# A change to a kernel

A Trainium2 kernel in Tile. Each change is traced through the code before it is run; then its result is given, and at the end why.

## The inputs

From the reference program:

~~~python
D_MODEL = 2048
BATCH = 1
SEQ = 256
DEPTH = 2
N_A_LAYERS = DEPTH // 2
N_B_LAYERS = DEPTH - N_A_LAYERS
CHUNK = 128
A_EXPAND = 2
A_WIDTH = A_EXPAND * D_MODEL
A_GROUPS = 8
A_GROUP_DIM = A_WIDTH // A_GROUPS
B_HEADS = 16
B_HEAD_DIM = D_MODEL // B_HEADS
B_WIDTH = B_HEADS * B_HEAD_DIM
Q_BLOCK = 128
DN_ALPHA = (2.0 * DEPTH) ** 0.25
DN_BETA = (8.0 * DEPTH) ** -0.25
LN_EPS = 1e-5
kernel_name = "yoco_gmlp_stickbreaking_deepnorm"
_drawn_inputs = setup_inputs
def setup_inputs(seed: int = 0) -> dict:
    key = jax.random.key(seed)
    ks = jax.random.split(key, 16)
    f32 = jnp.float32
    x = jax.random.normal(ks[0], (BATCH, SEQ, D_MODEL), f32)
    a_w_in = jax.random.normal(ks[1], (N_A_LAYERS, D_MODEL, 3 * A_WIDTH), f32) * D_MODEL ** -0.5
    a_b_in = 0.02 * jax.random.normal(ks[2], (N_A_LAYERS, 3 * A_WIDTH), f32)
    a_vln_g = 1.0 + 0.02 * jax.random.normal(ks[3], (N_A_LAYERS, A_WIDTH), f32)
    a_vln_b = 0.02 * jax.random.normal(ks[4], (N_A_LAYERS, A_WIDTH), f32)
    a_w_s = jax.random.normal(ks[5], (N_A_LAYERS, A_GROUPS, CHUNK, CHUNK), f32) * CHUNK ** -0.5
    a_b_s = 1.0 + 0.02 * jax.random.normal(ks[6], (N_A_LAYERS, A_GROUPS, CHUNK), f32)
    a_w_out = jax.random.normal(ks[7], (N_A_LAYERS, A_WIDTH, D_MODEL), f32) * (A_WIDTH ** -0.5 * DN_BETA)
    kv_w = jax.random.normal(ks[8], (D_MODEL, 2 * B_WIDTH), f32) * D_MODEL ** -0.5
    b_w_in = jax.random.normal(ks[9], (N_B_LAYERS, D_MODEL, 2 * B_WIDTH), f32) * D_MODEL ** -0.5
    b_w_out = jax.random.normal(ks[10], (N_B_LAYERS, B_WIDTH, D_MODEL), f32) * (B_WIDTH ** -0.5 * DN_BETA)
    ln_g = 1.0 + 0.02 * jax.random.normal(ks[11], (DEPTH, D_MODEL), f32)
    ln_b = 0.02 * jax.random.normal(ks[12], (DEPTH, D_MODEL), f32)
    return {"x": x, "a_w_in": a_w_in, "a_b_in": a_b_in, "a_vln_g": a_vln_g, "a_vln_b": a_vln_b,
            "a_w_s": a_w_s, "a_b_s": a_b_s, "a_w_out": a_w_out, "kv_w": kv_w,
            "b_w_in": b_w_in, "b_w_out": b_w_out, "ln_g": ln_g, "ln_b": ln_b}
def setup_inputs(seed=0):
    import zlib
    import numpy as np
    out = dict(_drawn_inputs(seed))
    spreads = {}
    factors = {'a_b_in': 8.0, 'a_vln_g': 8.0, 'a_vln_b': 8.0, 'a_b_s': 8.0}
    for name, (base, spread) in spreads.items():
        noise = np.random.default_rng([zlib.crc32(name.encode()), seed]).standard_normal(out[name].shape)
        drawn = base * np.exp(spread * noise) if base else spread * noise
        out[name] = __import__('jax').numpy.asarray(drawn.astype(out[name].dtype))
    for name, factor in factors.items():
        out[name] = (out[name] * factor).astype(out[name].dtype)
    return out
~~~

## The kernel

This version passes the check below.

~~~python
from contextlib import ExitStack
from itertools import zip_longest
import concourse.bass as bass
import concourse.tile as tile
from concourse import mybir
from concourse.masks import make_identity
from concourse._compat import with_exitstack
F32 = mybir.dt.float32
F32R = mybir.dt.float32r
AF = mybir.ActivationFunctionType
ALU = mybir.AluOpType
PSUM = bass.MemoryType.PSUM
P = 128
D = 2048
S = 256
NTOK = S // P
AW = 4096
G = 8
NT = 512
KD = D // P
KA = AW // P
HEADS = 16
HPT = NT // P
ALPHA = 4.0 ** 0.25
EPS = 1e-5
SCALE = float(P) ** -0.5
CK = 2
WB = 5
HPINS = {6: (0, 1)}
TAIL = 7
HEAD = 7
ACT_M = (1, 3)
PINS = {4: (0, 1), 5: (2, 3)}
WARM = 5
@with_exitstack
def trunk_kernel(ctx, tc, x, xT, w_in, b_in, vln_g, vln_b, w_sT, b_sT, w_out, kv_w, bw_in, bw_out, ln_g, ln_b, ln_gT, ln_bT, out):
    nc = tc.nc
    lead = ctx.enter_context(tc.tile_pool(name="lead", bufs=1))
    wraw = ctx.enter_context(tc.tile_pool(name="wraw", bufs=4))
    wspl = ctx.enter_context(tc.tile_pool(name="wspl", bufs=WB))
    big = ctx.enter_context(tc.tile_pool(name="big", bufs=26))
    bcp = ctx.enter_context(tc.tile_pool(name="bcp", bufs=3))
    const = ctx.enter_context(tc.tile_pool(name="const", bufs=1))
    small = ctx.enter_context(tc.tile_pool(name="small", bufs=4))
    ps_acc = ctx.enter_context(tc.tile_pool(name="ps_acc", bufs=4, space=PSUM))
    ps_aux = ctx.enter_context(tc.tile_pool(name="ps_aux", bufs=4, space=PSUM))
    uid = [0]
    def nm(s):
        uid[0] += 1
        return f"{s}_{uid[0]}"
    def big_tile(shape, dt, s):
        return big.tile(shape, dt, tag="big", name=nm(s))
    def aux(s):
        return ps_aux.tile([P, NT], F32, tag="aux", name=nm(s))
    last_w = []
    def bcast(row, q=nc.gpsimd, after=None):
        t = bcp.tile([P, NT], F32, tag="bc", name=nm("bc"))
        d = q.dma_start(t, row.partition_broadcast(P))
        if after:
            order(after, d)
        return t
    def split(hi, lo, src):
        h = nc.scalar.copy(hi, src)
        return h, nc.vector.tensor_tensor(out=lo, in0=src, in1=hi.bitcast(F32), op=ALU.subtract)
    def order(*ins):
        for a, b in zip(ins, ins[1:]):
            tc.add_manual_dep(b.ins, a.ins.name,
                              mybir.DependencyInfo(mybir.DependencyClass.NoSync, mybir.DependencyReason.DATA),
                              reason="issue order")
    def mm3(acc, ah, al, bh, bl, start, stop, **kw):
        first = nc.tensor.matmul(acc, lhsT=ah, rhs=bh, start=start, stop=False, **kw)
        nc.tensor.matmul(acc, lhsT=ah, rhs=bl, start=False, stop=False, **kw)
        nc.tensor.matmul(acc, lhsT=al, rhs=bh, start=False, stop=stop, **kw)
        return first
    lead.tile([P, P - P // 4], F32, name="pad")
    xTh = lead.tile([P, KD, S], F32R, name="xTh")
    xTl = lead.tile([P, KD, S], F32R, name="xTl")
    ident = lead.tile([P, P], F32, name="ident")
    ntri = lead.tile([P, P], F32R, name="ntri")
    nones = lead.tile([P, P], F32R, name="nones")
    tri_f = lead.tile([P, P], F32, name="tri_f")
    make_identity(nc, ident)
    zrow = big_tile([P, 512], F32, "zrow")
    nc.vector.memset(zrow, 0.0)
    eps_t = const.tile([P, 1], F32, name="eps_t")
    nc.vector.memset(eps_t, EPS)
    lut = small.tile([P, 1], F32, tag="lut", name="lut", bufs=1)
    nc.scalar.activation(lut, eps_t, AF.Gelu_apprx_tanh)
    wz = big_tile([P, 512], F32R, "wz")
    nc.vector.tensor_copy(wz, zrow)
    warm = aux("warm")
    for i in range(WARM):
        nc.tensor.matmul(warm[:, 0:512], lhsT=wz[:, 0:P], rhs=wz, start=(i == 0), stop=(i == WARM - 1))
    def load_chunk(wv, c, col0, spill=False, ahead=None):
        r = wraw.tile([P, CK, NT], F32, tag="raw", name=nm("raw"))
        src = wv[:, c * CK : (c + 1) * CK, col0 : col0 + NT]
        if not ahead:
            last_w[:] = [nc.sync.dma_start(r, src)]
        if spill:
            wh, wl = big_tile([P, CK, NT], F32R, "wh"), big_tile([P, CK, NT], F32R, "wl")
        else:
            wh = wspl.tile([P, CK, NT], F32R, tag="wh", name=nm("wh"))
            wl = wspl.tile([P, CK, NT], F32R, tag="wl", name=nm("wl"))
        if ahead:
            steps = []
            for j in range(CK):
                x_split = ahead(j - CK)
                nc.sync.dma_start(r[:, j, :], src[:, j, :])
                steps += [split(wh[:, j, :], wl[:, j, :], r[:, j, :]), x_split]
            for engine in zip(*steps):
                order(*engine)
        else:
            split(wh, wl, r)
        return wh, wl
    def gemm(w, col0, nk, stat, evac, tail=0, head=0, ahead=None, halves=False, cuts=1, after=None):
        w_ = NT // cuts
        accs = [ps_acc.tile([P, w_ if tok else NT], F32, tag="acc", name=nm("acc")) for tok in range(NTOK)]
        wv = w.rearrange("(k p) n -> p k n", p=P)
        nch = nk // CK
        wh, wl = [None] * nch, [None] * nch
        def load(c):
            halve = halves and c == 0
            if ahead and not halve:
                ahead(c)
            wh[c], wl[c] = load_chunk(wv, c, col0, spill=nch - tail <= c < nch - WB or c < head - WB, ahead=ahead if halve else None)
        full = [(slice(0, NT), accs[0])], [(slice(0, w_), accs[1])]
        for i in range(1, cuts):
            full[1].append((slice(i * w_, (i + 1) * w_), ps_aux.tile([P, w_], F32, tag="aux", name=nm("acc"))))
        def use(c, toks, pieces=full):
            first = None
            for j in range(CK):
                k = c * CK + j
                sh, sl = stat(k)
                for tok in toks:
                    ts = slice(tok * P, (tok + 1) * P)
                    for cs, acc in pieces[tok]:
                        m = mm3(acc, sh[:, ts], sl[:, ts], wh[c][:, j, cs], wl[c][:, j, cs],
                                start=(k == 0), stop=(k == nk - 1))
                        first = first or m
            return first
        both = list(range(NTOK))
        for c in range(head):
            if c < head - WB:
                load(c)
            else:
                with tc.issue_after(after[0][0] if c < 6 else after[1][0]):
                    load(c)
            first = use(c, [0])
            for m in HPINS.get(c, ()):
                order(after[1][1][m], first)
        for c in range(head):
            use(c, [1])
        for c in range(head, nch - tail):
            load(c)
            use(c, both)
        for c in range(nch - tail, nch):
            load(c)
            use(c, [0])
        if tail:
            pins = evac(0, accs[0]) or {}
            for cs, acc in full[1]:
                for c in range(nch - tail, nch):
                    first = use(c, [1], (None, [(cs, acc)]))
                    for t in pins.get(c - (nch - tail), ()):
                        order(t, first)
                evac(1, acc, cs)
        else:
            for tok in both:
                evac(tok, accs[tok])
    def rsqrt_var(mv, s, fill=None):
        ve = small.tile([P, 1], F32, tag="ve", name=nm("ve"))
        nc.vector.tensor_scalar(out=ve, in0=mv[:, 1:2], scalar1=EPS, scalar2=None, op0=ALU.add)
        sd = small.tile([P, 1], F32, tag="sd", name=nm("sd"))
        nc.scalar.activation(sd, ve, AF.Sqrt)
        y0 = small.tile([P, 1], F32, tag="y0", name=nm("y0"))
        fillers = fill() if fill else []
        chain = [nc.vector.reciprocal(y0, sd)]
        t = small.tile([P, 1], F32, tag="nt", name=nm("nt"))
        chain.append(nc.vector.tensor_scalar(out=t, in0=y0, scalar1=y0, scalar2=ve, op0=ALU.mult, op1=ALU.mult))
        t2 = small.tile([P, 1], F32, tag="nt2", name=nm("nt2"))
        chain.append(nc.vector.tensor_scalar(out=t2, in0=t, scalar1=-0.5, scalar2=1.5, op0=ALU.mult, op1=ALU.add))
        y1 = small.tile([P, 1], F32, tag="y1", name=nm(s))
        chain.append(nc.vector.tensor_tensor(out=y1, in0=y0, in1=t2, op=ALU.mult))
        order(*[i for pair in zip_longest(fillers, chain) for i in pair if i is not None])
        return y1, chain[-1]
    def aggregate(stats, s, fill=None):
        mv = small.tile([P, 2], F32, tag="mv", name=nm("mv"))
        nc.vector.bn_aggr(mv, stats)
        return mv, *rsqrt_var(mv, s, fill and (lambda: fill(mv)))
    def ln_apply(dst, src, mv, rstd, g, b):
        nc.vector.scalar_tensor_tensor(out=dst, in0=src, scalar=mv[:, 0:1], in1=g, op0=ALU.subtract, op1=ALU.mult)
        nc.vector.scalar_tensor_tensor(out=dst, in0=dst, scalar=rstd, in1=b, op0=ALU.mult, op1=ALU.add)
    xTv = xT.rearrange("(k p) t -> p k t", p=P)
    def load_xT(a, b, q):
        xr = big_tile([P, b - a, S], F32, "xTr")
        q.dma_start(xr, xTv[:, a:b, :])
        for i in range(a, b, 2):
            e = min(i + 2, b)
            done = split(xTh[:, i:e, :], xTl[:, i:e, :], xr[:, i - a : e - a, :])
        return done
    def xstat(k):
        return xTh[:, k, :], xTl[:, k, :]
    def x_ahead(c):
        if c < 0:
            return load_xT(c + CK, c + CK + 1, nc.scalar)
        else:
            load_xT(c * CK, (c + 1) * CK, nc.sync)
    vt = []
    vstats = const.tile([P, NTOK, G, 6], F32, name="vstats")
    for n in range(G):
        v = big_tile([P, NTOK, NT], F32, "v")
        vt.append(v)
        bias = []
        def ahead(c, n=n, bias=bias):
            if n == 0 and c < 0:
                return x_ahead(c)
            if n == 0:
                x_ahead(c)
            if c == 5:
                bias.append(bcast(b_in[AW + n * NT : AW + (n + 1) * NT], nc.sync, after=last_w[0]))
        def evac_v(tok, acc, v=v, bias=bias, n=n):
            nc.vector.tensor_tensor(out=v[:, tok, :], in0=acc, in1=bias[0], op=ALU.add)
            nc.scalar.activation(v[:, tok, :], v[:, tok, :], AF.Gelu_apprx_tanh)
            nc.vector.bn_stats(vstats[:, tok, n, :], v[:, tok, :])
        gemm(w_in, AW + n * NT, KD, xstat, evac_v, ahead=ahead, halves=n == 0)
    wsh = big_tile([P, G, P], F32R, "wsh")
    wsl = big_tile([P, G, P], F32R, "wsl")
    wsr = big_tile([P, G, P], F32, "wsr")
    nc.sync.dma_start(wsr, w_sT.rearrange("g s t -> s g t"))
    nc.gpsimd.affine_select(out=wsr, in_=wsr, pattern=[[0, G], [1, P]], base=0, channel_multiplier=-1,
                            compare_op=ALU.is_ge, fill=0.0)
    split(wsh, wsl, wsr)
    bs = const.tile([P, G], F32, name="bs")
    nc.sync.dma_start(bs, b_sT)
    vmv, vrs = [], []
    for tok in range(NTOK):
        m, r, _ = aggregate(vstats[:, tok, :, :], f"vrs{tok}")
        m2 = const.tile([P, 2], F32, name=f"vmv{tok}")
        r2 = const.tile([P, 1], F32, name=f"vrstd{tok}")
        nc.vector.tensor_copy(m2, m)
        nc.vector.tensor_copy(r2, r)
        vmv.append(m2)
        vrs.append(r2)
    zTh, zTl = [], []
    for n in range(G):
        gam = bcast(vln_g[n * NT : (n + 1) * NT])
        bet = bcast(vln_b[n * NT : (n + 1) * NT])
        v = vt[n]
        vh = big_tile([P, NTOK, NT], F32R, "vh")
        vl = big_tile([P, NTOK, NT], F32R, "vl")
        for tok in range(NTOK):
            ln_apply(v[:, tok, :], v[:, tok, :], vmv[tok], vrs[tok], gam, bet)
            split(vh[:, tok, :], vl[:, tok, :], v[:, tok, :])
        u = big_tile([P, NTOK, NT], F32, "u")
        ubias = bcast(b_in[n * NT : (n + 1) * NT])
        gt = big_tile([P, NTOK, NT], F32, "g")
        gbias = bcast(b_in[2 * AW + n * NT : 2 * AW + (n + 1) * NT])
        u_last = n % 2 == 1
        def gate(tok, gt=gt, u=u):
            nc.vector.tensor_tensor(out=gt[:, tok, :], in0=gt[:, tok, :], in1=u[:, tok, :], op=ALU.mult)
        def evac_u(tok, acc, u=u, bias=ubias, vh=vh, vl=vl, n=n, last=u_last):
            nc.vector.tensor_tensor(out=u[:, tok, :], in0=acc, in1=bias, op=ALU.add)
            nc.scalar.activation(u[:, tok, :], u[:, tok, :], AF.Gelu_apprx_tanh)
            mp = aux("mix")
            mm3(mp, wsh[:, n, :], wsl[:, n, :], vh[:, tok, :], vl[:, tok, :], True, True)
            nc.vector.scalar_tensor_tensor(out=u[:, tok, :], in0=mp, scalar=bs[:, n : n + 1], in1=u[:, tok, :],
                                           op0=ALU.add, op1=ALU.mult)
            if last:
                gate(tok)
        def evac_g(tok, acc, gt=gt, bias=gbias, last=not u_last):
            nc.vector.tensor_tensor(out=gt[:, tok, :], in0=acc, in1=bias, op=ALU.add)
            nc.scalar.activation(gt[:, tok, :], gt[:, tok, :], AF.Silu)
            if last:
                gate(tok)
        parts = [(n * NT, evac_u), (2 * AW + n * NT, evac_g)]
        for col0, evac in parts[::-1] if u_last else parts:
            gemm(w_in, col0, KD, xstat, evac)
        zh = big_tile([P, HPT, S], F32R, "zh")
        zl = big_tile([P, HPT, S], F32R, "zl")
        zTh.append(zh)
        zTl.append(zl)
        for half in range(2):
            tp = aux("ztp")
            for kk in range(2):
                for tok in range(NTOK):
                    c = (2 * half + kk) * P
                    nc.tensor.transpose(out=tp[:, (kk * NTOK + tok) * P : (kk * NTOK + tok + 1) * P],
                                        in_=gt[:, tok, c : c + P], identity=ident)
            hs = slice(2 * half, 2 * half + 2)
            split(zh[:, hs, :], zl[:, hs, :], tp.rearrange("p (k t) -> p k t", k=2))
    def residual_gemm(w, nk, stat, rt, layer, finish, fill=None, cuts=1):
        groups = 3 + cuts
        stats = [small.tile([P, groups, 6], F32, tag=f"st{tok}{cuts}", name=nm("st"), bufs=1) for tok in range(NTOK)]
        gb = []
        for n in range(4):
            last = n == 3
            def evac(tok, acc, cs=slice(0, NT), n=n, last=last):
                r = rt[n][:, tok, cs]
                with tc.high_priority():
                    nc.vector.scalar_tensor_tensor(out=r, in0=r, scalar=ALPHA, in1=acc, op0=ALU.mult, op1=ALU.add)
                    if last and cuts > 1 and tok == 0:
                        for i in range(cuts):
                            nc.vector.bn_stats(stats[tok][:, n + i, :], rt[n][:, tok, i * NT // cuts : (i + 1) * NT // cuts])
                    else:
                        nc.vector.bn_stats(stats[tok][:, n + cs.start * cuts // NT, :], r)
                    if last and cs.stop == NT:
                        mv, rstd, ins = aggregate(stats[tok], "lrs", fill and (lambda mv: fill(tok, mv, gb)))
                        return finish(tok, mv, rstd, gb, ins)
            if last:
                for m in range(4):
                    cs = slice(m * NT, (m + 1) * NT)
                    lt = big_tile([P, 2, NT], F32, "lgb")
                    g, b = lt[:, 0, :], lt[:, 1, :]
                    nc.gpsimd.dma_start(g, ln_g[layer, cs].partition_broadcast(P))
                    nc.gpsimd.dma_start(b, ln_b[layer, cs].partition_broadcast(P))
                    gb.append((g, b))
            gemm(w, n * NT, nk, stat, evac, tail=TAIL if last else 0, cuts=cuts if last else 1)
        return gb
    xv = x.rearrange("(c p) n -> p c n", p=P)
    rt = []
    for n in range(4):
        r = big_tile([P, NTOK, NT], F32, "r")
        nc.gpsimd.dma_start(r, xv[:, :, n * NT : (n + 1) * NT])
        rt.append(r)
    gT = const.tile([P, KD], F32, name="gT")
    bT = const.tile([P, KD], F32, name="bT")
    nc.gpsimd.dma_start(gT, ln_gT)
    nc.gpsimd.dma_start(bT, ln_bT)
    anchor = []
    def center(tok, mv, gb, m):
        r = rt[m][:, tok, :]
        return nc.vector.scalar_tensor_tensor(out=r, in0=r, scalar=mv[:, 0:1], in1=gb[m][0], op0=ALU.subtract, op1=ALU.mult)
    def fill1(tok, mv, gb):
        return [center(tok, mv, gb, m) for m in range(1)]
    def finish1(tok, mv, rstd, gb, ins):
        last = []
        anchor.append((ins.ins, last))
        for m in range(4):
            r = rt[m][:, tok, :]
            g, b = gb[m]
            with tc.issue_after(ins.ins):
                if m in ACT_M:
                    nc.vector.tensor_scalar(out=r, in0=r, scalar1=mv[:, 0:1], scalar2=rstd, op0=ALU.subtract, op1=ALU.mult)
                else:
                    if m >= 1:
                        center(tok, mv, gb, m)
                    nc.vector.scalar_tensor_tensor(out=r, in0=r, scalar=rstd, in1=b, op0=ALU.mult, op1=ALU.add)
            tp = aux("xtp")
            for kk in range(4):
                c = slice(kk * P, (kk + 1) * P)
                t = nc.tensor.transpose(out=tp[:, c], in_=r[:, c], identity=ident)
            last.append(t)
            if m in ACT_M:
                xf = bcp.tile([P, NT], F32, tag="bc", name=nm("xf"))
                for kk in range(4):
                    c, k = slice(kk * P, (kk + 1) * P), 4 * m + kk
                    nc.scalar.activation(xf[:, c], tp[:, c], AF.Identity, scale=gT[:, k : k + 1], bias=bT[:, k : k + 1])
                tp = xf
            ks, ts = slice(4 * m, 4 * m + 4), slice(tok * P, (tok + 1) * P)
            split(xTh[:, ks, ts], xTl[:, ks, ts], tp.rearrange("p (k t) -> p k t", k=4))
        return {c: [last[m] for m in ms] for c, ms in PINS.items()}
    def zstat(k):
        return zTh[k // HPT][:, k % HPT, :], zTl[k // HPT][:, k % HPT, :]
    gb0 = residual_gemm(w_out, KA, zstat, rt, 0, finish1, fill=fill1)
    nc.vector.memset(tri_f, -1.0)
    nc.vector.tensor_copy(nones, tri_f)
    nc.gpsimd.affine_select(out=tri_f, in_=tri_f, pattern=[[-1, P]], base=0, channel_multiplier=1,
                            compare_op=ALU.is_ge, fill=0.0)
    nc.vector.tensor_copy(ntri, tri_f)
    SC = S + P
    CUMSUM = {3: 0, 5: 1}
    def padded(s):
        t = big_tile([P, 2, NT], F32R, s)
        nc.vector.tensor_copy(t[:, :, 0:P], zero)
        return t
    zero = big_tile([P, 2, P], F32, "zero")
    nc.vector.memset(zero, 0.0)
    def scratch(s, w):
        return bcp.tile([P, 2, w], F32, tag="bc", name=nm(s))
    def diag(t):
        for h in range(2):
            d = t[:, h, 0:S].rearrange("p (c w) -> p c w", w=P)
            nc.gpsimd.affine_select(out=d, in_=d, pattern=[[0, 2], [1, P]], base=-1, channel_multiplier=-1,
                                    compare_op=ALU.is_ge, fill=0.0)
    sps, wts = [], []
    kw = dict(skip_group_check=True)
    def gemm_T(w, col0, evac, hook=None):
        accs = [ps_acc.tile([P, NT], F32, tag="acc", name=nm("acc")) for _ in range(2)]
        wv = w.rearrange("(k p) n -> p k n", p=P)
        for c in range(KD // CK):
            wh, wl = load_chunk(wv, c, col0)
            first = None
            for i in range(HPT):
                o = accs[i // 2][:, (i % 2) * S : (i % 2 + 1) * S]
                for j in range(CK):
                    k = c * CK + j
                    cs = slice(i * P, (i + 1) * P)
                    m = mm3(o, wh[:, j, cs], wl[:, j, cs], xTh[:, k, :], xTl[:, k, :],
                            start=(k == 0 and i % 2 == 0), stop=(k == KD - 1), **kw)
                    first = first or m
            if hook:
                hook(c, first)
        for i in range(2):
            evac(slice(2 * i, 2 * i + 2), accs[i].rearrange("p (h t) -> p h t", h=2))
    def scores(i, qT, kT):
        (qh, ql), (kh, kl) = qT, kT
        zps = []
        sp = scratch("sp", SC)
        for hh in range(2):
            h = 2 * i + hh
            zp = aux("zp")
            mm3(zp[:, 0:S], kh[:, h, P:S], kl[:, h, P:S], qh[:, h, :], ql[:, h, :], True, False, **kw)
            mm3(zp[:, S : 2 * S], kh[:, h, 0:P], kl[:, h, 0:P], qh[:, h, :], ql[:, h, :], False, False, **kw)
            nc.scalar.activation(sp[:, hh, :], zp[:, P:NT], AF.Abs)
            zps.append(zp)
        nc.scalar.activation(sp, sp, AF.Exp, scale=-1.0)
        nc.scalar.activation(sp, sp, AF.Ln, bias=1.0)
        for hh in range(2):
            nc.vector.scalar_tensor_tensor(out=sp[:, hh, :], in0=zps[hh][:, P:NT], scalar=0.0, in1=sp[:, hh, :],
                                           op0=ALU.max, op1=ALU.add)
        diag(sp)
        return zps, sp
    def weights(zps, sp, i, after):
        sph, spl = sps
        split(sph[:, :, P:NT], spl[:, :, P:NT], sp)
        w = scratch("w", SC)
        for hh, zp in enumerate(zps):
            for s_ in (sph, spl):
                m = nc.tensor.matmul(zp[:, P:NT], lhsT=ntri, rhs=s_[:, hh, P:NT], start=False, stop=False, **kw)
                order(after, m)
            for s_ in (sph, spl):
                m = nc.tensor.matmul(zp[:, S : 2 * S], lhsT=nones, rhs=s_[:, hh, 0:S], start=False, stop=s_ is spl, **kw)
                order(after, m)
            nc.scalar.activation(w[:, hh, :], zp[:, P:NT], AF.Exp)
        diag(w)
        split(wts[i][0][:, :, P:NT], wts[i][1][:, :, P:NT], w)
    def weighted(i, v, sg, z2h, z2l):
        vh, vl = v
        wh, wl = wts[i]
        op = aux("op")
        for hh in range(2):
            h = 2 * i + hh
            hs = slice(h * P, (h + 1) * P)
            o = op[:, hh * S : (hh + 1) * S]
            mm3(o, vh[:, 0, hs], vl[:, 0, hs], wh[:, hh, S:NT], wl[:, hh, S:NT], hh == 0, False, **kw)
            mm3(o, vh[:, 1, hs], vl[:, 1, hs], wh[:, hh, 0:S], wl[:, hh, 0:S], False, hh == 1, **kw)
        z2 = scratch("z2", S)
        i2 = slice(2 * i, 2 * i + 2)
        nc.vector.tensor_tensor(out=z2, in0=op.rearrange("p (h t) -> p h t", h=2), in1=sg[:, i2, :], op=ALU.mult)
        split(z2h[:, i2, :], z2l[:, i2, :], z2)
    z2s = []
    for j in range(4):
        v = big_tile([P, NTOK, NT], F32R, "avh"), big_tile([P, NTOK, NT], F32R, "avl")
        gemm(kv_w, D + j * NT, KD, xstat, lambda tok, acc, v=v: split(v[0][:, tok, :], v[1][:, tok, :], acc),
             head=HEAD if j == 0 else 0, after=anchor)
        if j == 0:
            sps += [padded("sph"), padded("spl")]
            wts += [(padded("wth"), padded("wtl")) for _ in range(HPT // 2)]
        kT = big_tile([P, HPT, S], F32R, "kTh"), big_tile([P, HPT, S], F32R, "kTl")
        gemm_T(kv_w, j * NT, lambda i, acc, kT=kT: split(kT[0][:, i, :], kT[1][:, i, :], acc))
        qT = big_tile([P, HPT, S], F32R, "qTh"), big_tile([P, HPT, S], F32R, "qTl")
        def evac_q(i, acc, qT=qT):
            h, l = qT[0][:, i, :], qT[1][:, i, :]
            nc.scalar.mul(h, acc, SCALE)
            nc.vector.scalar_tensor_tensor(out=l, in0=acc, scalar=SCALE, in1=h.bitcast(F32), op0=ALU.mult, op1=ALU.subtract)
        gemm_T(bw_in, j * NT, evac_q)
        if j == 0:
            for m in ACT_M:
                (g, b), r = gb0[m], rt[m]
                for t, op in ((g, ALU.mult), (b, ALU.add)):
                    nc.vector.tensor_tensor(out=r, in0=r, in1=t.unsqueeze(1).to_broadcast([P, NTOK, NT]), op=op)
        pre = nc.scalar.preload_act_table_set("natural_log_exp_and_others")
        tc.keep_in_program_order(pre)
        zz = [scores(i, qT, kT) for i in range(HPT // 2)]
        def hook(c, first, zz=zz):
            if c in CUMSUM:
                weights(*zz[CUMSUM[c]], CUMSUM[c], first)
        sg = big_tile([P, HPT, S], F32, "sg")
        gemm_T(bw_in, D + j * NT, lambda i, acc, sg=sg: nc.scalar.activation(sg[:, i, :], acc, AF.Silu), hook)
        z2h, z2l = big_tile([P, HPT, S], F32R, "z2h"), big_tile([P, HPT, S], F32R, "z2l")
        z2s.append((z2h, z2l))
        for i in range(HPT // 2):
            weighted(i, v, sg, z2h, z2l)
    def z2stat(k):
        h, l = z2s[k // HPT]
        return h[:, k % HPT, :], l[:, k % HPT, :]
    ov = out.rearrange("(c p) n -> p c n", p=P)
    def fill2(tok, mv, gb):
        return [center(tok, mv, gb, m) for m in range(3)]
    def finish2(tok, mv, rstd, gb, ins):
        steps = [ins]
        for m in range(4):
            r, b = rt[m][:, tok, :], gb[m][1]
            w_ = NT // 2 if m == 3 else NT
            for c in range(0, NT, w_):
                cs = slice(c, c + w_)
                steps.append(nc.vector.scalar_tensor_tensor(out=r[:, cs], in0=r[:, cs], scalar=rstd, in1=b[:, cs],
                                                            op0=ALU.mult, op1=ALU.add))
                nc.sync.dma_start(ov[:, tok, m * NT + c : m * NT + c + w_], r[:, cs])
            if m + 3 < 4:
                steps.append(center(tok, mv, gb, m + 3))
        order(*steps)
    residual_gemm(bw_out, KD, z2stat, rt, 1, finish2, fill=fill2, cuts=2)
_INS = ["x", "xT", "w_in", "b_in", "vln_g", "vln_b", "w_sT", "b_sT", "w_out", "kv_w", "bw_in", "bw_out", "ln_g", "ln_b", "ln_gT", "ln_bT"]
def kernel(x, a_w_in, a_b_in, a_vln_g, a_vln_b, a_w_s, a_b_s, a_w_out, kv_w, b_w_in, b_w_out, ln_g, ln_b):
    import numpy as np
    import concourse.bacc as bacc
    from concourse.bass_utils import run_bass_kernel_spmd
    c = np.ascontiguousarray
    x = np.asarray(x)
    arrays = {
        "x": c(x[0]),
        "xT": c(x[0].T),
        "w_in": c(a_w_in[0]),
        "b_in": c(a_b_in[0]),
        "vln_g": c(a_vln_g[0]),
        "vln_b": c(a_vln_b[0]),
        "w_sT": c(np.asarray(a_w_s)[0].transpose(0, 2, 1)),
        "b_sT": c(np.asarray(a_b_s)[0].T),
        "w_out": c(a_w_out[0]),
        "kv_w": c(kv_w),
        "bw_in": c(b_w_in[0]),
        "bw_out": c(b_w_out[0]),
        "ln_g": c(ln_g),
        "ln_b": c(ln_b),
        "ln_gT": c(np.asarray(ln_g)[0].reshape(KD, P).T),
        "ln_bT": c(np.asarray(ln_b)[0].reshape(KD, P).T),
    }
    nc = bacc.Bacc("TRN2", target_bir_lowering=False, num_devices=1)
    args = [nc.dram_tensor(f"in_{n}", arrays[n].shape, mybir.dt.from_np(arrays[n].dtype), kind="ExternalInput").ap()
            for n in _INS]
    args.append(nc.dram_tensor("out_0", (S, D), F32, kind="ExternalOutput").ap())
    with tile.TileContext(nc, schedule_with_timeline_sim=True) as tc:
        trunk_kernel(tc, *args)
    r = run_bass_kernel_spmd(nc, [{f"in_{n}": arrays[n] for n in _INS}], core_ids=[0])
    return r.results[0]["out_0"].reshape(1, S, D)
~~~

## The check

Each version is built for the chip and then run in the instruction-level simulator with its race detector on. The run must end, and the outputs must be finite and agree with the reference within bounds. A version can fail by a data race, a semaphore race, a deadlock, NaN or inf, wrong values, a read of memory that it has not written, or a refusal by the build. The simulator fills memory that was never written with NaN and refuses most reads of bytes that still belong to an earlier tile. Tile gives a tile its slot at its first write; tiles of one tag take their slots in the order in which the code first writes them, while other ready work may be reordered; a deadlock over slots is found when the kernel is built.

## Change 1, to the kernel above

~~~diff
--- before.py
+++ after.py
@@ -32,18 +32,23 @@
 ACT_M = (1, 3)
 PINS = {4: (0, 1), 5: (2, 3)}
 WARM = 5
+NP = 2
+def plan(nk, tail=0):
+    each = (nk - 2 * NP) // CK
+    one = ["P1", "Q5", "P2", 1, "P6", 1, "P7", 1, 1, "Q3"] + [1] * (each - 4)
+    zero = [0, "Q4"] + [0] * (each - tail - 1)
+    return one + zero
 @with_exitstack
 def trunk_kernel(ctx, tc, x, xT, w_in, b_in, vln_g, vln_b, w_sT, b_sT, w_out, kv_w, bw_in, bw_out, ln_g, ln_b, ln_gT, ln_bT, out):
     nc = tc.nc
     lead = ctx.enter_context(tc.tile_pool(name="lead", bufs=1))
-    wraw = ctx.enter_context(tc.tile_pool(name="wraw", bufs=4))
+    wraw = ctx.enter_context(tc.tile_pool(name="wraw", bufs=5))
     wspl = ctx.enter_context(tc.tile_pool(name="wspl", bufs=WB))
-    big = ctx.enter_context(tc.tile_pool(name="big", bufs=26))
+    big = ctx.enter_context(tc.tile_pool(name="big", bufs=25))
     bcp = ctx.enter_context(tc.tile_pool(name="bcp", bufs=3))
     const = ctx.enter_context(tc.tile_pool(name="const", bufs=1))
     small = ctx.enter_context(tc.tile_pool(name="small", bufs=4))
-    ps_acc = ctx.enter_context(tc.tile_pool(name="ps_acc", bufs=4, space=PSUM))
-    ps_aux = ctx.enter_context(tc.tile_pool(name="ps_aux", bufs=4, space=PSUM))
+    ps = ctx.enter_context(tc.tile_pool(name="ps", bufs=8, space=PSUM))
     uid = [0]
     def nm(s):
         uid[0] += 1
@@ -51,7 +56,7 @@
     def big_tile(shape, dt, s):
         return big.tile(shape, dt, tag="big", name=nm(s))
     def aux(s):
-        return ps_aux.tile([P, NT], F32, tag="aux", name=nm(s))
+        return ps.tile([P, NT], F32, tag="ps", name=nm(s))
     last_w = []
     def bcast(row, q=nc.gpsimd, after=None):
         t = bcp.tile([P, NT], F32, tag="bc", name=nm("bc"))
@@ -114,7 +119,7 @@
         return wh, wl
     def gemm(w, col0, nk, stat, evac, tail=0, head=0, ahead=None, halves=False, cuts=1, after=None):
         w_ = NT // cuts
-        accs = [ps_acc.tile([P, w_ if tok else NT], F32, tag="acc", name=nm("acc")) for tok in range(NTOK)]
+        accs = [ps.tile([P, w_ if tok else NT], F32, tag="ps", name=nm("acc")) for tok in range(NTOK)]
         wv = w.rearrange("(k p) n -> p k n", p=P)
         nch = nk // CK
         wh, wl = [None] * nch, [None] * nch
@@ -125,7 +130,7 @@
             wh[c], wl[c] = load_chunk(wv, c, col0, spill=nch - tail <= c < nch - WB or c < head - WB, ahead=ahead if halve else None)
         full = [(slice(0, NT), accs[0])], [(slice(0, w_), accs[1])]
         for i in range(1, cuts):
-            full[1].append((slice(i * w_, (i + 1) * w_), ps_aux.tile([P, w_], F32, tag="aux", name=nm("acc"))))
+            full[1].append((slice(i * w_, (i + 1) * w_), ps.tile([P, w_], F32, tag="ps", name=nm("acc"))))
         def use(c, toks, pieces=full):
             first = None
             for j in range(CK):
@@ -167,6 +172,119 @@
         else:
             for tok in both:
                 evac(tok, accs[tok])
+    kw = dict(skip_group_check=True)
+    def a_forms(h, l, p):
+        raw = big_tile([P, 2 * p, S], F32, "ar")
+        nc.vector.tensor_tensor(out=raw, in0=h.bitcast(F32), in1=l.bitcast(F32), op=ALU.add)
+        a11, a21, a12, a22 = [raw[:, k * p : (k + 1) * p, t * P : (t + 1) * P] for k in range(2) for t in range(2)]
+        f = big_tile([P, 4, p, P], F32, "af")
+        fh, fl = big_tile([P, 4, p, P], F32R, "afh"), big_tile([P, 4, p, P], F32R, "afl")
+        for i, (a, b, op) in enumerate([(a21, a22, ALU.subtract), (f[:, 0], a11, ALU.subtract),
+                                        (a11, a21, ALU.subtract), (a12, f[:, 1], ALU.add)]):
+            nc.vector.tensor_tensor(out=f[:, i], in0=a, in1=b, op=op)
+        split(fh, fl, f)
+        return fh, fl
+    def block(w, cols, nk, stat, forms, p, plan, snap, final, tail=0, before_tail=None):
+        wv = w.rearrange("(k p) n -> p k n", p=P)
+        b = [None] * 4
+        def bank(i):
+            if b[i] is None:
+                b[i] = ps.tile([P, NT], F32, tag="ps", name=nm("acc"))
+                return b[i], True
+            return b[i], False
+        def load(k, half, keep=False):
+            r = big_tile([P, CK, NT], F32, "sraw") if keep else wraw.tile([P, CK, NT], F32, tag="raw", name=nm("raw"))
+            nc.sync.dma_start(r[:, 0:p, :], wv[:, k : k + p, cols[half] : cols[half] + NT])
+            return r[:, 0:p, :]
+        def add(dst, src):
+            nc.vector.tensor_tensor(out=dst, in0=dst, in1=src, op=ALU.add)
+        raw = {}
+        def product(i, src, a):
+            wh = wspl.tile([P, CK, NT], F32R, tag="wh", name=nm("wh"))
+            wl = wspl.tile([P, CK, NT], F32R, tag="wl", name=nm("wl"))
+            split(wh[:, 0:p, :], wl[:, 0:p, :], src)
+            acc, new = bank(i)
+            for j in range(p):
+                ah, al = a(j)
+                mm3(acc, ah, al, wh[:, j, :], wl[:, j, :], new and j == 0, j == p - 1, **kw)
+            return acc
+        def quarter(k0, tok):
+            def a(j):
+                return tuple(t[:, tok * P : (tok + 1) * P] for t in stat(k0 + j))
+            return a
+        def form(i):
+            return lambda j: (forms[0][:, i, j, :], forms[1][:, i, j, :])
+        def P1():
+            raw["x"], raw["y"], raw["z"] = load(0, 0, keep=True), load(0, 1), load(p, 1)
+            snap("P1", product(1, raw["x"], quarter(0, 0)))
+            add(raw["x"], raw["y"])
+        def Q5():
+            snap("Q5", product(2, raw["x"], form(0)))
+            add(raw["x"], raw["z"])
+            add(raw["y"], raw["z"])
+        def P2():
+            raw["w"] = load(p, 0)
+            product(0, raw["w"], quarter(p, 0))
+        def P6():
+            snap("P6", product(1, raw["x"], form(1)))
+            add(raw["x"], raw["w"])
+        def P7():
+            snap("P7", product(1, raw["y"], form(2)))
+        def Q3():
+            product(2, raw["z"], form(3))
+        def Q4():
+            product(1, raw["x"], quarter(p, 1))
+        steps = dict(P1=P1, Q5=Q5, P2=P2, P6=P6, P7=P7, Q3=Q3, Q4=Q4)
+        left = {h: [2 * p + c * CK for c in range((nk - 2 * p) // CK)] for h in (0, 1)}
+        def use(half, k0, wh, wl, toks):
+            first = None
+            for j in range(CK):
+                k = k0 + j
+                sh, sl = stat(k)
+                for tok in toks:
+                    ts = slice(tok * P, (tok + 1) * P)
+                    acc, new = bank(2 * half + tok)
+                    m = mm3(acc, sh[:, ts], sl[:, ts], wh[:, j, :], wl[:, j, :], new, k == nk - 1, **kw)
+                    first = first or m
+            return first
+        for s in plan:
+            if isinstance(s, str):
+                steps[s]()
+                continue
+            k = left[s].pop(0)
+            wh, wl = load_chunk(wv, k // CK, cols[s])
+            use(s, k, wh, wl, (1, 0) if s else (0, 1))
+            if not left[s]:
+                for tok in range(NTOK):
+                    final(tok, s, b[2 * s + tok])
+        if tail:
+            before_tail()
+            late = []
+            for i, k in enumerate(left[0]):
+                late.append((k, *load_chunk(wv, k // CK, cols[0], spill=i < len(left[0]) - WB)))
+                use(0, *late[-1], (0,))
+            pins = final(0, 0, b[0]) or {}
+            for i, chunk in enumerate(late):
+                first = use(0, *chunk, (1,))
+                for t in pins.get(i, ()):
+                    order(t, first)
+            final(1, 0, b[1])
+        assert len(left[0]) == tail and not left[1]
+    def bias_block(w, cols, nk, stat, forms, p, plan, bias, dst, then):
+        def snap(name, acc):
+            tok, half = dict(P1=(0, 0), Q5=(1, 1), P6=(0, 1), P7=(1, 1))[name]
+            d = dst(tok, half)
+            if name == "P7":
+                nc.vector.tensor_tensor(out=d, in0=d, in1=acc, op=ALU.subtract)
+            elif name == "P6":
+                nc.vector.tensor_tensor(out=d, in0=bias[half], in1=acc, op=ALU.subtract)
+            else:
+                nc.vector.tensor_tensor(out=d, in0=acc, in1=bias[half], op=ALU.add)
+        def final(tok, half, acc):
+            d = dst(tok, half)
+            nc.vector.tensor_tensor(out=d, in0=acc, in1=bias[half] if (tok, half) == (1, 0) else d, op=ALU.add)
+            then(tok, half)
+        block(w, cols, nk, stat, forms, p, plan, snap, final)
     def rsqrt_var(mv, s, fill=None):
         ve = small.tile([P, 1], F32, tag="ve", name=nm("ve"))
         nc.vector.tensor_scalar(out=ve, in0=mv[:, 1:2], scalar1=EPS, scalar2=None, op0=ALU.add)
@@ -205,9 +323,14 @@
             return load_xT(c + CK, c + CK + 1, nc.scalar)
         else:
             load_xT(c * CK, (c + 1) * CK, nc.sync)
+    def pair_bias(*cols):
+        t = big_tile([P, 2, NT], F32, "pb")
+        for i, c in enumerate(cols):
+            nc.gpsimd.dma_start(t[:, i, :], b_in[c : c + NT].partition_broadcast(P))
+        return [t[:, i, :] for i in range(2)]
     vt = []
     vstats = const.tile([P, NTOK, G, 6], F32, name="vstats")
-    for n in range(G):
+    for n in range(2):
         v = big_tile([P, NTOK, NT], F32, "v")
         vt.append(v)
         bias = []
@@ -223,6 +346,17 @@
             nc.scalar.activation(v[:, tok, :], v[:, tok, :], AF.Gelu_apprx_tanh)
             nc.vector.bn_stats(vstats[:, tok, n, :], v[:, tok, :])
         gemm(w_in, AW + n * NT, KD, xstat, evac_v, ahead=ahead, halves=n == 0)
+    xforms = a_forms(xTh[:, 0 : 2 * NP, :], xTl[:, 0 : 2 * NP, :], NP)
+    for n in range(2, G, 2):
+        pair = [big_tile([P, NTOK, NT], F32, "v") for _ in range(2)]
+        vt += pair
+        bias = pair_bias(AW + (n + 1) * NT, AW + n * NT)
+        def v_then(tok, half, pair=pair, n=n):
+            d = pair[1 - half][:, tok, :]
+            nc.scalar.activation(d, d, AF.Gelu_apprx_tanh)
+            nc.vector.bn_stats(vstats[:, tok, n + 1 - half, :], d)
+        bias_block(w_in, (AW + (n + 1) * NT, AW + n * NT), KD, xstat, xforms, NP, plan(KD), bias,
+                   lambda tok, half, pair=pair: pair[1 - half][:, tok, :], v_then)
     wsh = big_tile([P, G, P], F32R, "wsh")
     wsl = big_tile([P, G, P], F32R, "wsl")
     wsr = big_tile([P, G, P], F32, "wsr")
@@ -252,29 +386,20 @@
             ln_apply(v[:, tok, :], v[:, tok, :], vmv[tok], vrs[tok], gam, bet)
             split(vh[:, tok, :], vl[:, tok, :], v[:, tok, :])
         u = big_tile([P, NTOK, NT], F32, "u")
-        ubias = bcast(b_in[n * NT : (n + 1) * NT])
         gt = big_tile([P, NTOK, NT], F32, "g")
-        gbias = bcast(b_in[2 * AW + n * NT : 2 * AW + (n + 1) * NT])
-        u_last = n % 2 == 1
-        def gate(tok, gt=gt, u=u):
-            nc.vector.tensor_tensor(out=gt[:, tok, :], in0=gt[:, tok, :], in1=u[:, tok, :], op=ALU.mult)
-        def evac_u(tok, acc, u=u, bias=ubias, vh=vh, vl=vl, n=n, last=u_last):
-            nc.vector.tensor_tensor(out=u[:, tok, :], in0=acc, in1=bias, op=ALU.add)
-            nc.scalar.activation(u[:, tok, :], u[:, tok, :], AF.Gelu_apprx_tanh)
-            mp = aux("mix")
-            mm3(mp, wsh[:, n, :], wsl[:, n, :], vh[:, tok, :], vl[:, tok, :], True, True)
-            nc.vector.scalar_tensor_tensor(out=u[:, tok, :], in0=mp, scalar=bs[:, n : n + 1], in1=u[:, tok, :],
-                                           op0=ALU.add, op1=ALU.mult)
-            if last:
-                gate(tok)
-        def evac_g(tok, acc, gt=gt, bias=gbias, last=not u_last):
-            nc.vector.tensor_tensor(out=gt[:, tok, :], in0=acc, in1=bias, op=ALU.add)
-            nc.scalar.activation(gt[:, tok, :], gt[:, tok, :], AF.Silu)
-            if last:
-                gate(tok)
-        parts = [(n * NT, evac_u), (2 * AW + n * NT, evac_g)]
-        for col0, evac in parts[::-1] if u_last else parts:
-            gemm(w_in, col0, KD, xstat, evac)
+        cols = (2 * AW + n * NT, n * NT)
+        def ug_then(tok, half, gt=gt, u=u, vh=vh, vl=vl, n=n):
+            if half:
+                nc.scalar.activation(u[:, tok, :], u[:, tok, :], AF.Gelu_apprx_tanh)
+                mp = aux("mix")
+                mm3(mp, wsh[:, n, :], wsl[:, n, :], vh[:, tok, :], vl[:, tok, :], True, True)
+                nc.vector.scalar_tensor_tensor(out=u[:, tok, :], in0=mp, scalar=bs[:, n : n + 1], in1=u[:, tok, :],
+                                               op0=ALU.add, op1=ALU.mult)
+            else:
+                nc.scalar.activation(gt[:, tok, :], gt[:, tok, :], AF.Silu)
+                nc.vector.tensor_tensor(out=gt[:, tok, :], in0=gt[:, tok, :], in1=u[:, tok, :], op=ALU.mult)
+        bias_block(w_in, cols, KD, xstat, xforms, NP, plan(KD), pair_bias(*cols),
+                   lambda tok, half, gt=gt, u=u: (gt, u)[half][:, tok, :], ug_then)
         zh = big_tile([P, HPT, S], F32R, "zh")
         zl = big_tile([P, HPT, S], F32R, "zl")
         zTh.append(zh)
@@ -288,16 +413,36 @@
                                         in_=gt[:, tok, c : c + P], identity=ident)
             hs = slice(2 * half, 2 * half + 2)
             split(zh[:, hs, :], zl[:, hs, :], tp.rearrange("p (k t) -> p k t", k=2))
-    def residual_gemm(w, nk, stat, rt, layer, finish, fill=None, cuts=1):
+    def residual_gemm(w, nk, stat, forms, rt, layer, finish, fill=None, cuts=1):
         groups = 3 + cuts
         stats = [small.tile([P, groups, 6], F32, tag=f"st{tok}{cuts}", name=nm("st"), bufs=1) for tok in range(NTOK)]
-        gb = []
+        gb, evacs = [], []
+        def load_gb():
+            for m in range(4):
+                cs = slice(m * NT, (m + 1) * NT)
+                lt = big_tile([P, 2, NT], F32, "lgb")
+                g, b = lt[:, 0, :], lt[:, 1, :]
+                nc.gpsimd.dma_start(g, ln_g[layer, cs].partition_broadcast(P))
+                nc.gpsimd.dma_start(b, ln_b[layer, cs].partition_broadcast(P))
+                gb.append((g, b))
+        def snap(name, acc, n):
+            tok, half = dict(P1=(0, 0), Q5=(1, 1), P6=(0, 1), P7=(1, 1))[name]
+            r = rt[n + 1 - half][:, tok, :]
+            if name == "P7":
+                nc.vector.tensor_tensor(out=r, in0=r, in1=acc, op=ALU.subtract)
+            else:
+                nc.vector.scalar_tensor_tensor(out=r, in0=r, scalar=ALPHA, in1=acc, op0=ALU.mult,
+                                               op1=ALU.subtract if name == "P6" else ALU.add)
         for n in range(4):
             last = n == 3
-            def evac(tok, acc, cs=slice(0, NT), n=n, last=last):
+            paired = n < 2 or cuts == 1
+            def evac(tok, acc, cs=slice(0, NT), n=n, last=last, paired=paired):
                 r = rt[n][:, tok, cs]
                 with tc.high_priority():
-                    nc.vector.scalar_tensor_tensor(out=r, in0=r, scalar=ALPHA, in1=acc, op0=ALU.mult, op1=ALU.add)
+                    if paired and (tok, n % 2) != (1, 1):
+                        nc.vector.tensor_tensor(out=r, in0=r, in1=acc, op=ALU.add)
+                    else:
+                        nc.vector.scalar_tensor_tensor(out=r, in0=r, scalar=ALPHA, in1=acc, op0=ALU.mult, op1=ALU.add)
                     if last and cuts > 1 and tok == 0:
                         for i in range(cuts):
                             nc.vector.bn_stats(stats[tok][:, n + i, :], rt[n][:, tok, i * NT // cuts : (i + 1) * NT // cuts])
@@ -306,15 +451,17 @@
                     if last and cs.stop == NT:
                         mv, rstd, ins = aggregate(stats[tok], "lrs", fill and (lambda mv: fill(tok, mv, gb)))
                         return finish(tok, mv, rstd, gb, ins)
-            if last:
-                for m in range(4):
-                    cs = slice(m * NT, (m + 1) * NT)
-                    lt = big_tile([P, 2, NT], F32, "lgb")
-                    g, b = lt[:, 0, :], lt[:, 1, :]
-                    nc.gpsimd.dma_start(g, ln_g[layer, cs].partition_broadcast(P))
-                    nc.gpsimd.dma_start(b, ln_b[layer, cs].partition_broadcast(P))
-                    gb.append((g, b))
-            gemm(w, n * NT, nk, stat, evac, tail=TAIL if last else 0, cuts=cuts if last else 1)
+            if not paired:
+                if last:
+                    load_gb()
+                gemm(w, n * NT, nk, stat, evac, tail=TAIL if last else 0, cuts=cuts if last else 1)
+            elif n % 2:
+                ends = evacs.pop(), evac
+                block(w, (n * NT, (n - 1) * NT), nk, stat, forms, NP, plan(nk, TAIL if last else 0),
+                      lambda name, acc, n=n: snap(name, acc, n - 1),
+                      lambda tok, half, acc, ends=ends: ends[1 - half](tok, acc), tail=TAIL if last else 0, before_tail=load_gb)
+            else:
+                evacs.append(evac)
         return gb
     xv = x.rearrange("(c p) n -> p c n", p=P)
     rt = []
@@ -361,7 +508,8 @@
         return {c: [last[m] for m in ms] for c, ms in PINS.items()}
     def zstat(k):
         return zTh[k // HPT][:, k % HPT, :], zTl[k // HPT][:, k % HPT, :]
-    gb0 = residual_gemm(w_out, KA, zstat, rt, 0, finish1, fill=fill1)
+    zforms = a_forms(zTh[0], zTl[0], NP)
+    gb0 = residual_gemm(w_out, KA, zstat, zforms, rt, 0, finish1, fill=fill1)
     nc.vector.memset(tri_f, -1.0)
     nc.vector.tensor_copy(nones, tri_f)
     nc.gpsimd.affine_select(out=tri_f, in_=tri_f, pattern=[[-1, P]], base=0, channel_multiplier=1,
@@ -383,9 +531,8 @@
             nc.gpsimd.affine_select(out=d, in_=d, pattern=[[0, 2], [1, P]], base=-1, channel_multiplier=-1,
                                     compare_op=ALU.is_ge, fill=0.0)
     sps, wts = [], []
-    kw = dict(skip_group_check=True)
     def gemm_T(w, col0, evac, hook=None):
-        accs = [ps_acc.tile([P, NT], F32, tag="acc", name=nm("acc")) for _ in range(2)]
+        accs = [ps.tile([P, NT], F32, tag="ps", name=nm("acc")) for _ in range(2)]
         wv = w.rearrange("(k p) n -> p k n", p=P)
         for c in range(KD // CK):
             wh, wl = load_chunk(wv, c, col0)
@@ -481,6 +628,8 @@
         z2s.append((z2h, z2l))
         for i in range(HPT // 2):
             weighted(i, v, sg, z2h, z2l)
+        if j == 0:
+            z2forms = a_forms(z2h, z2l, NP)
     def z2stat(k):
         h, l = z2s[k // HPT]
         return h[:, k % HPT, :], l[:, k % HPT, :]
@@ -500,7 +649,7 @@
             if m + 3 < 4:
                 steps.append(center(tok, mv, gb, m + 3))
         order(*steps)
-    residual_gemm(bw_out, KD, z2stat, rt, 1, finish2, fill=fill2, cuts=2)
+    residual_gemm(bw_out, KD, z2stat, z2forms, rt, 1, finish2, fill=fill2, cuts=2)
 _INS = ["x", "xT", "w_in", "b_in", "vln_g", "vln_b", "w_sT", "b_sT", "w_out", "kv_w", "bw_in", "bw_out", "ln_g", "ln_b", "ln_gT", "ln_bT"]
 def kernel(x, a_w_in, a_b_in, a_vln_g, a_vln_b, a_w_s, a_b_s, a_w_out, kv_w, b_w_in, b_w_out, ln_g, ln_b):
     import numpy as np
~~~

### Trace

1. Hunks in diff order.
 - `plan` and `NP = 2` are new. `wraw` goes from 4 to 5 bufs and `big` from 26 to 25. `ps_acc` (4) and `ps_aux` (4) merge into `ps` (8, tag "ps").
 - `aux`, the `gemm` accumulators and the cut accumulator move to tag "ps". `kw` moves up.
 - `a_forms`, `block` and `bias_block` are added: four PSUM banks, seven products, ordinary chunks.
 - The v loop keeps plain `gemm` for n=0,1 and uses pairs for n=2..7. `pair_bias` holds the biases in "big".
 - The u and g gemms become one block. `residual_gemm` uses blocks for paired n.
 - `zforms` and `z2forms` are added. `gemm_T` moves to "ps".

2. Space. A "big" slot is 2·512·4 = 4096 B, and so is a "raw" slot. One is added and one removed, so the sum is unchanged. `raw` [4,256] and `f` [4,2,128] in `a_forms` are also 4096 B. PSUM stays at 8 banks.

3. Algebra, a place where one sign would give wrong values. Rows are tokens and the inner halves are k=0,1 and k=2,3. The comprehension yields (k0,t0), (k0,t1), (k1,t0), (k1,t1), bound to a11, a21, a12, a22, which is correct.
 - The forms are f0=a21−a22, f1=f0−a11, f2=a11−a21, f3=a12+f1. The raws are x=B11, y=B12, z=B22, w=B21.
 - P1: bank1 = a11·B11, snapped to (0,0). Then x=B11+B12.
 - Q5: bank2 = f0·x, snapped to (1,1). Then x=B11+B12+B22 and y=B12+B22.
 - P2: bank0 = a12·B21.
 - P6: bank1 += f1·x, call it U. d(0,1) = bias−U. Then x += B21.
 - P7: bank1 += f2·y. d(1,1) −= bank1.
 - Q3: bank2 += f3·B22. Q4: bank1 += a22·x.

4. Outputs.
 - (0,0) = a11B11 + a12B21.
 - (0,1): Q5−U = a11B12 + a11B22 − (a21−a22)B22. Adding Q3 leaves a11B12 + a12B22.
 - (1,1): Q5−U−P7 = a21B12 + a22B22.
 - (1,0): U+P7 = a21B11 − a22(B11+B12+B22). Adding Q4 gives a21B11 + a22B21.
 All four are right.

5. Do ordinary chunks enter a bank before its snap? In `plan`, chunks `1` start after Q5 and touch only banks 2 and 3; bank 2 is snapped at Q5 and bank 3 is never snapped. Chunks `0` touch banks 0 and 1 after P7, the last bank1 snap. For KD, each=6: four `1`s, Q3, then two more; half 1 finishes after Q3. The zero list has one `0`, Q4, five `0`s. For KA with tail 7, each=14: ten `1`s follow Q3, and 1+6=7 `0`s leave 7, matching the assert. No bank is contaminated.

6. PSUM bits. `bank(i)` returns True once, and `new and j == 0` gives start to the first matmul over all 512 columns. The later ones have start=False, so they add where the bit is set, as the Trainium skill's PSUM page states. A vector read does not alter the bits, and that page allows a synchronised partial read. Every product ends with stop, and `skip_group_check` is passed; stop has no effect on the bits. Snap against next product is a tracked dependency on the same tile.

7. Operands and sources. `bias[half]` minus acc has one PSUM input. `f[:, 0]` is [P,2,128], equal to the a blocks. `forms[0][:, i, j, :]` is [P,128] in F32R, written by `split`. d(0,0), d(1,1) and d(0,1) are written by snaps before `final` reads them; (1,0) takes the bias directly. In v, half 0 is pair[1], with statistics index n+1−half. In u/g, half 1 is u and finishes first, so the gate product reads a finished u.

8. Residual. `snap(name, acc, n - 1)` picks rt[n−half], and `ends[1 - half]` picks the matching evac. Only (tok 1, odd n) applies ALPHA in evac; P1, Q5 and P6 apply it elsewhere, P7 does not. Layer 1 pairs n=0,1 and runs 2,3 through `gemm`, with `paired` False there. `load_gb` runs before any `finish` in both layers. The lambda returns evac's result, so pins arrive.

9. "raw" slots: y is held to P7, z to Q3, w to P6. Sequence: y, z, w, c, c fill five. After P6 w is free and after P7 y is free, so the third and fourth `1` find slots although z is held. Slots come from a free pool, so z's slot is not demanded. Can Q3 be blocked? No, since it needs only wspl, whose earlier chunks have been consumed.

10. "big" slots, by code order, limit 25.
 - u/g at n: v 7−n, zT 2n, xforms 2, wsh/wsl 2, vh/vl/u/g 4, pb and x 2, giving 17+n, so 24 at n=7. zh/zl come after pb, x, vh, vl are released.
 - `zforms`: zT 16 + rt 4 + at most 4 = 24; then 22 plus x = 23.
 - Tail of layer 0: is zT 16 + rt 4 + lgb 4 + spill 4 = 28 too many? By then k up to 17 is consumed in half 0 and all of half 1, so zT[0..3] are released, leaving 8+4+4+4 = 20.
 - j=3: rt 4, z2 6, z2forms 2, sps 2, wts 4, av 2, kT 2, qT 2 = 24. kT and qT end at `scores`, before sg, z2h and z2l: 20+3 = 23.
 - Layer 1 tail: z2 8, rt 4, lgb 4, spill (c=1,2) 4 = 20.
 The count stays within the pool everywhere.

11. "ps" slots. u/g block 4 + mix 2 + ztp 2 = 8, with releases along the way. Attention: zp 4 + accs 2, then op 2. Layer 0 tail: b0, b1 and four xtp. The kv head's accumulator now follows tok 1's xtp tiles in tag order. Does that contradict an ordering edge? `order(after[1][1][m], first)` puts tok 1's transposes of m = 0 and 1 before chunk 6, and no edge puts chunks 0..5 before the transposes. Tok 1's chain needs no wspl tile, so the head's held weights cannot stop it. Only a delay results.

12. Tail: `late` holds five wspl pairs and two spilled. PINS index 4,5 order tok 0 transposes before tok 1 matmuls; those transposes need rt, gb, the mean and rstd, ident and a free bank. No cycle.

13. Accuracy: only 4 of the k tiles go through the products, whose sums are re-split into hi and lo, so rounding growth is small.

14. No fault was found. The riskiest new access is bank1's repeated accumulate after reads, closed by `new and j == 0` and the tracked snap; next is the 24-of-25 peak in "big". The forecast is a pass, with residual doubt on slot scheduling.

Verdict before the run: it passes the check (chance of passing: 88 in 100).

### Result

The version passed the check. It also gave the right result on a Trainium2 chip.

## Why change 1 passed

A near version deadlocked:

~~~text
DeadlockException: Deadlock detected!
Tile lgb_960_5003 (needed by I-5004, InstDMACopy from kernel.py::450) is waiting for a slot of tag 'big' of pool 'big' (bufs=25); all of that tag's slots are held by afh_847_4382, afl_848_4383, lgb_957_4994, lgb_958_4997, lgb_959_5000, r_841_4367, r_842_4369, r_843_4371, r_844_4373, zh_340_1824, zh_411_2185, zh_482_2546, zh_553_2907, zh_624_3268, zh_695_3629, zh_766_3990, zh_837_4351, zl_341_1825, zl_412_2186, zl_483_2547, zl_554_2908, zl_625_3269, zl_696_3630, zl_767_3991, zl_838_4352.
[cut]
~~~

From that version to this one:

~~~diff
--- before.py
+++ after.py
@@ -185,5 +185,5 @@
         split(fh, fl, f)
         return fh, fl
-    def block(w, cols, nk, stat, forms, p, plan, snap, final, tail=0):
+    def block(w, cols, nk, stat, forms, p, plan, snap, final, tail=0, before_tail=None):
         wv = w.rearrange("(k p) n -> p k n", p=P)
         b = [None] * 4
@@ -259,4 +259,5 @@
                     final(tok, s, b[2 * s + tok])
         if tail:
+            before_tail()
             late = []
             for i, k in enumerate(left[0]):
@@ -417,4 +418,12 @@
         stats = [small.tile([P, groups, 6], F32, tag=f"st{tok}{cuts}", name=nm("st"), bufs=1) for tok in range(NTOK)]
         gb, evacs = [], []
+        def load_gb():
+            for m in range(4):
+                cs = slice(m * NT, (m + 1) * NT)
+                lt = big_tile([P, 2, NT], F32, "lgb")
+                g, b = lt[:, 0, :], lt[:, 1, :]
+                nc.gpsimd.dma_start(g, ln_g[layer, cs].partition_broadcast(P))
+                nc.gpsimd.dma_start(b, ln_b[layer, cs].partition_broadcast(P))
+                gb.append((g, b))
         def snap(name, acc, n):
             tok, half = dict(P1=(0, 0), Q5=(1, 1), P6=(0, 1), P7=(1, 1))[name]
@@ -443,13 +452,7 @@
                         mv, rstd, ins = aggregate(stats[tok], "lrs", fill and (lambda mv: fill(tok, mv, gb)))
                         return finish(tok, mv, rstd, gb, ins)
-            if last:
-                for m in range(4):
-                    cs = slice(m * NT, (m + 1) * NT)
-                    lt = big_tile([P, 2, NT], F32, "lgb")
-                    g, b = lt[:, 0, :], lt[:, 1, :]
-                    nc.gpsimd.dma_start(g, ln_g[layer, cs].partition_broadcast(P))
-                    nc.gpsimd.dma_start(b, ln_b[layer, cs].partition_broadcast(P))
-                    gb.append((g, b))
             if not paired:
+                if last:
+                    load_gb()
                 gemm(w, n * NT, nk, stat, evac, tail=TAIL if last else 0, cuts=cuts if last else 1)
             elif n % 2:
@@ -457,5 +460,5 @@
                 block(w, (n * NT, (n - 1) * NT), nk, stat, forms, NP, plan(nk, TAIL if last else 0),
                       lambda name, acc, n=n: snap(name, acc, n - 1),
-                      lambda tok, half, acc, ends=ends: ends[1 - half](tok, acc), tail=TAIL if last else 0)
+                      lambda tok, half, acc, ends=ends: ends[1 - half](tok, acc), tail=TAIL if last else 0, before_tail=load_gb)
             else:
                 evacs.append(evac)
~~~

The place most easily broken is the "big" pool, 25 slots, in the layer-0 block for `n` = 2 and 3.

On entry it holds sixteen zh/zl tiles, four r tiles and the two split forms: 22. P1's `load(0, 0, keep=True)` adds x, making 23. Four lgb tiles on top would need 27.

`before_tail()` under `if tail:` keeps this right. It runs after every plan step, so x and the forms have had their last readers: sixteen plus four r plus four lgb is 24. Half 1 and k up to 17 are consumed as well, which lets the first four zh/zl pairs go before the spilled chunks: 8+4+4+4 = 20.

The near version ran the same lgb loop under `if last:` before calling `block`. Its message lists two forms, three lgb, four r, eight zh and eight zl: 25, with `lgb_960_5003` waiting. The forms and zh/zl still had readers in that block, the r tiles and lgb wait for its `finish`, and its x is first written after the lgb tiles of the same tag. The cycle is read from the code; the message names holders and waiter.

Tag order comes from the stated Tile rule. Layer 1 keeps the early call safely: `if not paired:` leads to `gemm`, with no x or forms; its tail counts 20.

The trace in hindsight. The forecast was right. Step 10 decided it: it counts lgb after the plan, when "k up to 17 is consumed in half 0 and all of half 1", and reaches 20. Recounted, that holds, as do 17+n, 24 and 23. It does not name `before_tail` as the line responsible, and step 14 ranks bank1 above the pool.

Step 8 is false in "Only (tok 1, odd n) applies ALPHA in evac": that holds for paired n. In layer 1, n = 2 and 3 have `paired` False, so the `else` applies ALPHA for both tokens.

The pass settles the slot doubts of steps 9 to 12 at build, and the chip run the values. No step rested on left-out lines.

To carry over. When a block gains its own kept tiles in a shared tag, count the slots where each long-lived tile is first written, in code order, and check that tiles needed only at the end are first written after the block's temporaries have had their last reader.
